# A change to a kernel

A Trainium2 kernel in raw Bass. Each change is traced through the code before it is run; then its result is given, and at the end why.

## The inputs

From the reference program:

~~~python
D_MODEL = 1024
BATCH = 1
SEQ = 512
DEPTH = 1
HG_HEADS = 4
HG_HEAD_K = 128
HG_HEAD_V = 128
HG_KEY = HG_HEADS * HG_HEAD_K
HG_VAL = HG_HEADS * HG_HEAD_V
GLA_HEADS = 4
GLA_HEAD_K = 64
GLA_HEAD_V = 128
GLA_KEY = GLA_HEADS * GLA_HEAD_K
GLA_VAL = GLA_HEADS * GLA_HEAD_V
GLA_GATE_RANK = 16
GLA_GATE_NORMALIZER = 16.0
MIX_WIDTH = HG_VAL + GLA_VAL
IN_SPLITS = (HG_KEY, HG_KEY, HG_VAL, HG_VAL, GLA_KEY, GLA_KEY, GLA_VAL, GLA_GATE_RANK, GLA_VAL)
IN_WIDTH = sum(IN_SPLITS)
CHUNK = 64
PEER_HEADS = 8
PEER_N_KEYS = 128
PEER_N_EXPERTS = PEER_N_KEYS * PEER_N_KEYS
PEER_QUERY_DIM = 256
PEER_HALF = PEER_QUERY_DIM // 2
PEER_TOPK = 16
PEER_BLOCK = 128
EPS = 1e-6
D_MIX = D_MODEL
HEAD_DIM = 64
RET_WIDTH = D_MIX // 2
SB_WIDTH = D_MIX - RET_WIDTH
N_RET_HEADS = RET_WIDTH // HEAD_DIM
N_SB_HEADS = SB_WIDTH // HEAD_DIM
RET_CHUNK = 128
SB_BLOCK = 128
ROPE_BASE = 10000.0
IN_COLS = 4 * RET_WIDTH + 3 * SB_WIDTH
N_KEYS = 128
N_EXPERTS = N_KEYS * N_KEYS
def setup_inputs(seed=0):
    out = dict(first_inputs(seed))
    for name, value in second_inputs(seed + 1).items():
        if name != "x":
            out[name + "_2"] = value
    return out
def setup_inputs(seed=0):
    import zlib
    import numpy as np
    out = dict(_drawn_inputs(seed))
    spreads = {}
    factors = {'hg_lower_logits': 3.486,
     'hg_norm_g': 2.736,
     'sb_q_gain_2': 2.977,
     'sb_k_gain_2': 3.081,
     'gla_norm_g': 3.164,
     'norm2_g': 2.691}
    for name, (base, spread) in spreads.items():
        noise = np.random.default_rng([zlib.crc32(name.encode()), seed]).standard_normal(out[name].shape)
        drawn = base * np.exp(spread * noise) if base else spread * noise
        out[name] = __import__('jax').numpy.asarray(drawn.astype(out[name].dtype))
    for name, factor in factors.items():
        out[name] = (out[name] * factor).astype(out[name].dtype)
    return out
~~~

## The kernel

This version passes the check below. Parts that the changes do not touch are left out, as marked.

~~~python
from contextlib import ExitStack
import numpy as np
import concourse.bass as bass
from concourse import mybir
F32 = mybir.dt.float32
U32 = mybir.dt.uint32
I32 = mybir.dt.int32
ALU = mybir.AluOpType
ACT = mybir.ActivationFunctionType
AX_X = mybir.AxisListType.X
P = 128
D = 1024
KC = D // P
SEQ = 512
NT = SEQ // P
SEC = 512
CHUNK = 64
NCH = SEQ // CHUNK
EPS = 1e-6
NH, TOPK, NKEY = 8, 16, 128
SLOTS = NH * TOPK
RING = 4
GATHERED = (0, 1)
DENSE = (2, 3)
ND = len(DENSE) * P
QUARTERS = 4
QA = NKEY // QUARTERS
BODIES = NH
BLOCKS = QA // BODIES
UV = 4
BATCH = 4
BATCHES = ND // BATCH // BODIES
STEP_GROUPS = len(GATHERED) * (NH * TOPK // RING) // (QUARTERS * BODIES)
AHEAD = 4
GROUPS = SLOTS // RING
IN_TILE = (64, 32, 16, 8, 4, 2, 1)
NLEV = len(IN_TILE) + 1
NEG = -3.0e38
TWO_PI = 6.283185307179586
ROUND = 12582912.0
# ... lines 41 to 59 left out
def by_scalar(batch):
    return batch % 4 != 3
class Chain:
    def __init__(self, eng, sem):
        self.eng, self.sem, self.n = eng, sem, 0
    def restart(self):
        self.eng.sem_clear(self.sem)
        self.n = 0
    def __call__(self, ins, lag=0):
        self.n += 1
        ins.then_inc(self.sem, 1)
        if self.n > lag:
            self.eng.wait_ge(self.sem, self.n - lag)
class Seen:
    def __init__(self, eng):
        self.eng, self.n = eng, {}
    def next(self, sem, by=1):
        self.n[sem.name] = self.n.get(sem.name, 0) + by
        self.eng.wait_ge(sem, self.n[sem.name])
def build(nc, a, out, mod_dram, two_pi):
    with ExitStack() as ctx:
        def sb(name, cols, dt=F32):
            return ctx.enter_context(nc.sbuf_tensor(name, [P, cols], dt))[:, :]
        def sem(name):
            return ctx.enter_context(nc.semaphore(name))
        psum = ctx.enter_context(nc.psum_tensor("psum", [P, 8 * 512], F32))[:, :]
        ps = [psum[:, n * 512:(n + 1) * 512] for n in range(8)]
        x = sb("x", NT * D).rearrange("p (t d) -> p t d", t=NT)
        hn = sb("hn", NT * D).rearrange("p (t d) -> p t d", t=NT)
# ... lines 89 to 93 left out
        modm = sb("mod", 6 * D)
        mod = modm.rearrange("p (r d) -> p r d", r=6)
        rows = sb("rows", 3 * D).rearrange("p (r d) -> p r d", r=3)
        tmp = sb("tmp", 12 * 256)
        srow = sb("srow", 1024)
# ... lines 99 to 101 left out
        def part(base, at_kib, kib, dt=F32):
            v = base[:, int(at_kib * 256):int((at_kib + kib) * 256)]
            return v if dt == F32 else v.bitcast(dt)
# ... lines 105 to 109 left out
        NQK = len(IN_TILE) + 2
# ... lines 111 to 134 left out
        gates = [part(big, 32 - 32 * b, 32) for b in range(2)]
        ub = [part(modm, 4 * b, 4).rearrange("p (k n) -> p k n", k=KC) for b in range(UV)]
        vb = [rows[:, 0, :], rows[:, 1, :], srow, part(tmp, 0, 4)]
        zero_row = modm[0:1, 4096:4608]
        iaT, nibT, gT = [hT[:, n, 0:ND] for n in range(3)]
        zg = [hT[:, 3 + n, 0:ND] for n in range(4)]
        ga = [hT[:, 7, b * 128:(b + 1) * 128].rearrange("p (t a) -> p t a", t=BATCH) for b in range(2)]
        hits = [part(lev_, 2 * b, 2) for b in range(2)]
        y = ysum = part(tmp, 8, 4)
        bv = [part(tmp, 0.5 * t, 0.5) for t in range(NT)]
        bp = [part(tmp, 2 + 0.5 * t, 0.5, U32) for t in range(NT)]
        pai = part(modm, 17, 0.5, U32)
        paf, ia, ib, idf = [part(modm, 17.5 + 0.5 * n, 0.5) for n in range(4)]
        idx = part(tmp, 4, 2, U32)
        gate = part(tmp, 6, 2)
        rqT, rkT, sqT, skT = [part(big, 8 * n, 8).rearrange("p (g n) -> p g n", g=4) for n in range(4)]
        rv = part(big, 32, 8).rearrange("p (t n) -> p t n", t=NT)
        sv = part(big, 40, 8).rearrange("p (t n) -> p t n", t=NT)
        rg = part(big, 48, 8).rearrange("p (t n) -> p t n", t=NT)
        dec = [part(big, 56 + 2 * b, 2) for b in range(2)]
        sin = part(big, 60, 0.5).rearrange("p (t n) -> p t n", t=NT)
        nsin = part(big, 60.5, 0.5).rearrange("p (t n) -> p t n", t=NT)
        cos = part(big, 61, 0.5).rearrange("p (t n) -> p t n", t=NT)
        ang = part(big, 61.5, 0.5).rearrange("p (t n) -> p t n", t=NT)
        turn = part(big, 62, 0.5).rearrange("p (t n) -> p t n", t=NT)
        rt = [part(tmp, 2 * n, 2) for n in range(2)]
        sq = part(tmp, 4, 2)
        t3 = part(tmp, 6, 2)
        ab = [part(tmp, 2 * n, 2) for n in range(2)]
        stay = [part(big, 8 * n, 8).rearrange("p (j n) -> p j n", j=NT) for n in range(2)]
        scr = part(tmp, 8, 4)
        pos = small[:, 200:204].bitcast(I32)
        posf = small[:, 204:208]
        freq = small[:, 208:240]
        iota = small[:, 240:256]
        ss = small[:, 0:32]
        var = small[:, 32:64]
        std = small[:, 64:96]
        rs = small[:, 96:128]
        nt_ = small[:, 128:160]
        a8, g8, c8 = [small[:, n:n + RING] for n in (160, 168, 176)]
        i8 = [small[:, 184 + 8 * b:184 + 8 * b + RING].bitcast(U32) for b in range(2)]
        ccol = sb("ccol", 64)
# ... lines 178 to 183 left out
        sticks = lev_[:, 0:3 * P].rearrange("p (m n) -> p m n", m=3)
        ada_b = [srow[0:1, 512:1024], tmp[0:1, 8 * 256:10 * 256]]
        mod_row = [rows[0:1, 2, 0:SEC], tmp[0:1, 10 * 256:12 * 256]]
        ones = sb("ones", P)
        c_top, c_dve, c_act, c_pool = sem("choice_step"), sem("dve_step"), sem("act_step"), sem("pool_step")
# ... lines 189 to 191 left out
        keys_in = sem("keys_landed")
        row_in = sem("rows_landed")
        w_landed = [sem(f"w_landed{s}") for s in range(2)]
        dec_in = [sem(f"decay_landed{s}") for s in range(2)]
# ... lines 196 to 199 left out
        tr_free = [sem(f"transposed_read{b}") for b in range(2)]
        src_ready = sem("to_transpose")
        ss_done = sem("squares_ready")
        var_ready = sem("variance_ready")
        std_ready = sem("deviation_ready")
        act_to_dve = sem("act_to_dve")
        dve_to_act = sem("dve_to_act")
        x_ready = sem("x_ready")
        ex_sub = sem("exponents_ready")
# ... lines 209 to 215 left out
        pv_done = sem("values_summed")
        pv_used = sem("values_read")
        low_done = sem("low_rank_done")
        low_copied = sem("low_rank_copied")
        low_used = sem("low_rank_read")
        sc_done = sem("keys_scored")
        sc_used = sem("key_scores_copied")
        top_ready = sem("experts_chosen")
        u_in = [sem(f"u_landed{b}") for b in range(RING)]
        v_in = [sem(f"v_landed{b}") for b in range(RING)]
        u_free, v_free = sem("u_slots_free"), sem("v_slots_free")
        act_in, act_out, c8_ready = sem("gelu_wanted"), sem("gelu_ready"), sem("weights_of_group_ready")
        ada_done = sem("modulation_done")
        ada_copied = sem("modulation_copied")
        ada_stored = sem("modulation_stored")
        mod_in = sem("modulation_landed")
        z_done = sem("sticks_scored")
        z_used = sem("sticks_read")
        ln_ready = sem("softplus_ready")
        sp_ready = sem("stays_ready")
        ar_done = sem("stick_logs_summed")
        w_exp = sem("weights_raised")
        wt_ready = sem("weights_ready")
        picks_ready = sem("dense_picks_ready")
        picks_turned = sem("dense_picks_turned")
        picks_copied = sem("dense_picks_copied")
        all_chosen = sem("all_experts_chosen")
        ub_in = [sem(f"u_block_landed{b}") for b in range(UV)]
# ... lines 244 to 251 left out
        def cols(w, k):
            return [(w, s * SEC) for s in range(k)]
# ... lines 254 to 260 left out
        before = [sum(outputs[:n]) for n in range(len(order) + 1)]
# ... lines 262 to 267 left out
        def _(sp):
            def load_section(n):
                w, at = order[n]
                if n >= 2:
                    if n - 2 in ada_at:
                        sp.wait_ge(ada_done, ada_at.index(n - 2) + 1)
                    else:
                        sp.wait_ge(pj_done, before[n - 1])
                sp.dma_start(wsec[n % 2], w[:, at:at + SEC].rearrange("(k p) n -> p k n", p=P)).then_inc(w_landed[n % 2], 16)
            def expert_blocks(layer):
                sp.wait_ge(all_chosen, layer + 1)
                with sp.Fori(0, NKEY // UV) as i:
                    for b in range(UV):
                        at = layer * NKEY + AHEAD + 1 - UV + b
                        sp.wait_ge(blk_done, i * UV + at)
                        sp.dma_start(ub[b], layer_uT[layer][:, bass.ds(i * (UV * D) + b * D, D)]
                                     .rearrange("p (k n) -> p k n", k=KC)).then_inc(ub_in[b], 16)
                        sp.wait_ge(blk_summed, i * UV + at)
                        sp.dma_start(vb[b], layer_v[layer][bass.ds(i * (UV * P) + b * P, P), :]).then_inc(vb_in[b], 16)
            for t in range(NT):
                sp.dma_start(x[:, t, :], a["x"][t * P:(t + 1) * P, :]).then_inc(x_in, 16)
            sp.dma_start(rows[:, 0, :], a["norm1_g"].partition_broadcast(P)).then_inc(row_in, 16)
            sp.dma_start(ident, a["c_ident"]).then_inc(cst_in, 16)
            sp.dma_start(levels, a["c_levels"]).then_inc(cst_in, 16)
# ... lines 292 to 297 left out
            with nc.allow_non_contiguous_dma(reason="a few hundred values, one to a partition"):
# ... lines 299 to 301 left out
                sp.dma_start(pos, a["positions_2"].rearrange("(t p) -> p t", p=P)).then_inc(cst_in, 16)
            sp.dma_start(srow[:, 0:128], a["hg_norm_g"].partition_broadcast(P)).then_inc(cst_in, 16)
            sp.dma_start(srow[:, 128:256], a["gla_norm_g"].partition_broadcast(P)).then_inc(cst_in, 16)
            sp.dma_start(rows[:, 1, :], a["norm2_g"].partition_broadcast(P)).then_inc(row_in, 16)
            def modulation(n):
                if n:
                    sp.wait_ge(ada_done, n)
                sp.dma_start(ada_b[n // NH], a["ada_b_2"][None, n * SEC:(n + 1) * SEC]).then_inc(ada_row_in, 16)
                if ada_at[n] + 2 < 25:
                    load_section(ada_at[n] + 2)
                sp.wait_ge(ada_copied, n + 1)
                sp.dma_start(mod_dram[:, n * SEC:(n + 1) * SEC], mod_row[n // NH]).then_inc(ada_stored, 16)
            for n in range(9):
                load_section(n)
            sp.wait_ge(low_done, 2)
            for n in range(NH):
                modulation(n)
            sp.wait_ge(pv_used, 8)
            sp.wait_ge(ada_stored, 16 * NH)
            sp.dma_start(keysT, layer_keys[0].rearrange("d (m n) -> d m n", m=16)).then_inc(keys_in, 16)
            sp.dma_start(rows[:, 2, :], a["norm_f_g"].partition_broadcast(P)).then_inc(keys_in, 16)
            for n in range(17, 23):
                load_section(n)
            sp.wait_ge(src_ready, 2 * NT)
            for n in range(NH, 12):
                modulation(n)
            sp.wait_ge(ada_stored, 16 * 12)
            expert_blocks(0)
            sp.wait_ge(dense_done, 1)
            sp.wait_ge(v_free, RING + len(GATHERED) * SLOTS)
            sp.dma_start(modm, mod_dram[0, :].partition_broadcast(P)).then_inc(mod_in, 16)
            load_section(25)
            load_section(26)
            sp.wait_ge(src_ready, 3 * NT)
            sp.dma_start(rows[:, 0, :], a["norm1_gain_2"].partition_broadcast(P)).then_inc(row_in, 16)
            sp.dma_start(rows[:, 1, :], a["norm2_gain_2"].partition_broadcast(P)).then_inc(row_in, 16)
            sp.dma_start(srow[:, 0:512], a["ret_norm_gain_2"].partition_broadcast(P)).then_inc(row_in, 16)
            sp.dma_start(srow[:, 512:576], a["sb_q_gain_2"].partition_broadcast(P)).then_inc(row_in, 16)
            sp.dma_start(srow[:, 576:640], a["sb_k_gain_2"].partition_broadcast(P)).then_inc(row_in, 16)
            sp.dma_start(srow[:, 640:704], a["sb_out_gain_2"].partition_broadcast(P)).then_inc(row_in, 16)
            sp.dma_start(lev_[:, 0:3 * P], a["c_sticks"]).then_inc(row_in, 16)
            for n in range(27, 32):
                load_section(n)
            for h in range(8):
                if h >= 2:
                    sp.wait_ge(wt_ready, NT * (h - 1))
                else:
# ... lines 349 to 351 left out
            load_section(33)
            sp.wait_ge(pv_used, 8 + 16)
            sp.dma_start(keysT, layer_keys[1].rearrange("d (m n) -> d m n", m=16)).then_inc(keys_in, 16)
            for n in range(34, 38):
# ... lines 356 to 365 left out
            def next_bank():
                n = n_out[0]
                n_out[0] += 1
                if n >= 2:
                    pe.wait_ge(pj_free[n % 2], n // 2)
                return ps[n % 2]
            def section():
                n = n_sec[0]
                n_sec[0] += 1
                pe.wait_ge(w_landed[n % 2], 16 * (n // 2 + 1))
                return wsec[n % 2]
            def project_tokens():
                w = section()
                for t in range(NT):
                    bank = next_bank()
                    for k in range(KC):
                        last = nc.tensor.matmul(bank, hT[:, k, t * P:(t + 1) * P], w[:, k, :], start=k == 0, stop=k == KC - 1)
                    last.then_inc(pj_done, 1)
            def project_columns():
                w = section()
                for c in range(SEC // P):
                    bank = next_bank()
                    for k in range(KC):
                        last = nc.tensor.matmul(bank, w[:, k, c * P:(c + 1) * P], hT[:, k, :], start=k == 0, stop=k == KC - 1)
                    last.then_inc(pj_done, 1)
            def transpose4(blocks):
                n = n_tr[0]
                n_tr[0] += 1
                if n >= 2:
                    pe.wait_ge(tr_free[n % 2], n // 2)
                for b, s in enumerate(blocks):
                    last = nc.tensor.transpose(ps[2 + n % 2][:, b * P:(b + 1) * P], s, ident)
                last.then_inc(tr_done, 1)
            def transposes_read():
                for b in range(2):
                    pe.wait_ge(tr_free[b], n_tr[0] // 2)
            def transpose_tokens():
                for t in range(NT):
                    seen.next(src_ready)
                    for b in range(2):
                        transpose4([hn[:, t, (4 * b + c) * P:(4 * b + c + 1) * P] for c in range(4)])
                transposes_read()
            def queries(layer):
                pe.wait_ge(keys_in, 16 * (2 + layer))
                def scores_of(m):
                    n = n_out[0] - 1 if m < 15 else n_out[0]
                    n -= 1
                    pe.wait_ge(pj_free[n % 2], n // 2 + 1)
                    if m >= 4:
                        pe.wait_ge(sc_used, 16 * layer + m - 3)
                    for t in range(NT):
                        last = nc.tensor.matmul(ps[4 + m % 4][:, t * P:(t + 1) * P], qst[m % 2][:, t * P:(t + 1) * P],
                                                keysT[:, m, :], start=True, stop=True)
                    last.then_inc(sc_done, 1)
# ... lines 420 to 438 left out
                def held(s, value):
                    pe.wait_ge(picks_copied, turned)
                    pe.wait_ge(s, value)
# ... lines 442 to 457 left out
                def block_in(e, i):
                    at = layer * NKEY + e
                    held(ub_in[e % UV], i * (BLOCKS // UV * 16) + (16 * (at // UV) + 16))
                    held(blk_gelu, i * BLOCKS + (at + AHEAD - 1))
                    for k in range(KC):
                        last = nc.tensor.matmul(ps[4 + e % 2][:, 0:ND], ub[e % UV][:, k, :], hT[:, k, ND:SEQ],
                                                start=k == 0, stop=k == KC - 1)
                    last.then_inc(blk_done, 1)
                def block_out(e, i):
                    at = layer * NKEY + e
                    held(vb_in[e % UV], i * (BLOCKS // UV * 16) + (16 * (at // UV) + 16))
                    held(blk_ready, i * BLOCKS + (at + 1))
                    for n in range(len(DENSE)):
                        for c in range(2):
                            last = nc.tensor.matmul(y_dense[n][:, c * 512:(c + 1) * 512], zg[e % 4][:, n * P:(n + 1) * P],
                                                    vb[e % UV][:, c * 512:(c + 1) * 512], start=False, stop=False)
                    last.then_inc(blk_summed, 1)
# ... lines 475 to 482 left out
                def step_(q, i, last_step=False):
                    for j in range(BLOCKS):
                        e = q * QA + j
                        if not (last_step and j >= BLOCKS - 2):
                            block_in(e + 2, i)
                        block_out(e, i)
                        if q + 1 < QUARTERS:
                            spread_batch(q + 1, i, 2 * j)
                            spread_batch(q + 1, i, 2 * j + 1)
# ... lines 492 to 540 left out
            def values(h, st, v_of, width, first=False):
                if not first:
                    seen.next(pv_used)
                for t in range(NT):
                    for j in range(t + 1):
                        last = nc.tensor.matmul(ps[0][:, t * width:(t + 1) * width], st[:, j, t * P:(t + 1) * P], v_of(j),
                                                start=j == 0, stop=j == t)
                last.then_inc(pv_done, 1)
            def values1(h):
                pe.wait_ge(st_ready, (h + 1) * NT)
                pe.wait_ge(far_copied, h + 1)
                m, c = (0, h) if h < 4 else (1, h - 4)
                values(h, st1[h % 2], lambda j: v1[:, m, j, c * P:(c + 1) * P], P, first=h == 0)
            def modulation(n):
                if n in (0, NH):
                    pe.wait_ge(pj_free[1], n_out[0] // 2)
                w = section()
                if n >= 1:
                    pe.wait_ge(ada_copied, n)
                for k in range(KC):
                    nc.tensor.matmul(ps[1][0:1, :], ccol[:, KC + k:KC + k + 1], w[:, k, :], start=k == 0, stop=False)
                seen.next(ada_row_in, 16)
                nc.tensor.matmul(ps[1][0:1, :], ones[0:1, 0:1], ada_b[n // NH], start=False, stop=True).then_inc(ada_done, 1)
# ... lines 564 to 584 left out
            def project_and_turn():
                w = section()
                for t in range(NT):
                    bank = next_bank()
                    for k in range(KC):
                        last = nc.tensor.matmul(bank, hT[:, k, t * P:(t + 1) * P], w[:, k, :], start=k == 0, stop=k == KC - 1)
                    last.then_inc(pj_done, 1)
                    if t:
                        turn_one()
                turn_one()
            n_turn = [0]
            def turn_one():
                r = rt[n_turn[0] % 2]
                n_turn[0] += 1
                seen.next(src_ready)
                transpose4([r[:, c * P:(c + 1) * P] for c in range(4)])
# ... lines 601 to 623 left out
            def score(h, j, bank, start, stop):
                prt = heads[h % 2]
                return nc.tensor.matmul(bank[:, 0:SEQ - j * P], skT[prt, h // 2, j * P:(j + 1) * P],
                                        sqT[prt, h // 2, j * P:SEQ], start=start, stop=stop)
# ... lines 628 to 656 left out
        def _(act):
            seen, step, steps = Seen(act), Chain(act, c_act), Chain(act, c_spread)
            n_out, n_tr = [0], [0]
            def projected():
                n = n_out[0]
                n_out[0] += 1
                act.wait_ge(pj_done, n + 1)
                return ps[n % 2], pj_free[n % 2]
            def skip(k):
                n_out[0] += k
            def turned(dst):
                n = n_tr[0]
                n_tr[0] += 1
                act.wait_ge(tr_done, n + 1)
                nc.scalar.activation(dst, ps[2 + n % 2].rearrange("p (c n) -> p c n", c=4), ACT.Copy).then_inc(tr_free[n % 2], 1)
            def turn_tokens():
                for t in range(NT):
                    for b in range(2):
                        turned(hT[:, 4 * b:4 * b + 4, t * P:(t + 1) * P])
            def root(n):
                seen.next(var_ready)
                nc.scalar.activation(std[:, 0:n], var[:, 0:n], ACT.Sqrt).then_inc(std_ready, 1)
            def squares(t):
                nc.scalar.activation(hn[:, t, :], x[:, t, :], ACT.Square, accum_out=ss[:, t:t + 1]).then_inc(ss_done, 1)
            def head_out(h, width, at, done):
                act.wait_ge(pv_done, done)
                nc.scalar.activation(hn[:, :, at + h * width:at + (h + 1) * width],
                                     ps[0][:, 0:NT * width].rearrange("p (t n) -> p t n", t=NT), ACT.Copy).then_inc(pv_used, 1)
            for t in range(NT):
                act.wait_ge(x_in, 16 * NT)
# ... lines 687 to 725 left out
            def modulation(n):
                act.wait_ge(ada_done, n + 1)
                if n:
                    act.wait_ge(ada_stored, 16 * n)
                nc.scalar.activation(mod_row[n // NH], ps[1][0:1, :], ACT.Copy).then_inc(ada_copied, 1)
# ... lines 731 to 744 left out
                        act.wait_ge(pv_done, h - 1)
                    st = st1[h % 2]
                    nc.scalar.activation(st[:, 0:2, 256:512], ps[2].rearrange("p (j n) -> p j n", j=2), ACT.Copy)
                    nc.scalar.activation(st[:, 0, P:2 * P], ps[3][:, 0:P], ACT.Copy)
                    nc.scalar.activation(st[:, 2, 3 * P:4 * P], ps[3][:, P:2 * P], ACT.Copy).then_inc(far_copied, 1)
                    if h >= 1:
                        head_out(h - 1, P, 0, h)
                    h += 1
            modulation(7)
            head_out(7, P, 0, 8)
            act.wait_ge(pv_used, 8)
            def squares_of_heads(n):
                for t in range(NT):
                    if n == 16:
                        seen.next(dve_to_act)
                    nc.scalar.activation(scr, hn[:, t, :], ACT.Square).then_inc(ss_done, 1)
                    root(n)
            def mixed_to_queries(layer):
                turn_tokens()
                skip(2 * NT)
                for t in range(NT):
                    n = n_out[0] - NT + t
                    act.wait_ge(pj_free[n % 2], n // 2 + 1)
                    squares(t)
                root(NT)
                turn_tokens()
            squares_of_heads(8)
            mixed_to_queries(0)
            def queries(layer):
                for m in range(16):
                    bank, free = projected()
                    if m >= 2:
                        act.wait_ge(sc_done, 16 * layer + m - 1)
                    nc.scalar.activation(qst[m % 2], bank, ACT.Copy).then_inc(free, 1)
            def gate_exp(t):
                seen.next(dve_to_act)
                nc.scalar.activation(gate[:, t * SLOTS:(t + 1) * SLOTS], gate[:, t * SLOTS:(t + 1) * SLOTS], ACT.Exp)\
                    .then_inc(act_to_dve, 1)
# ... lines 783 to 792 left out
                def held(s, value):
                    act.wait_ge(picks_copied, layer + 1)
                    act.wait_ge(s, value)
                def step_picks(q, i):
                    steps.restart()
                    steps(nc.scalar.activation(picks[:, 2, :], nibT[:, bass.ds(i * (BATCH * BATCHES), BATCH * BATCHES)], ACT.Copy))
# ... lines 799 to 812 left out
                def block_gelu(e, i):
                    at = layer * NKEY + e
                    held(blk_summed, i * BLOCKS + (at + 1))
                    held(blk_done, i * BLOCKS + (at + AHEAD + 1))
                    nc.scalar.activation(zg[e % 4], ps[4 + e % 2][:, 0:ND], ACT.Gelu).then_inc(blk_gelu, 1)
                def group_gelu(g, i):
                    act.wait_ge(act_in, i * STEP_GROUPS + (g + 1))
                    nc.scalar.activation(g8, a8, ACT.Gelu).then_inc(act_out, 1)
# ... lines 821 to 828 left out
                def step_(q, i, last_step=False):
                    if q + 1 < QUARTERS:
                        step_picks(q + 1, i)
                    for j in range(BLOCKS):
                        e = q * QA + j
                        if not (last_step and j >= BLOCKS - 2):
                            block_gelu(e + 2, i)
                        if q + 1 < QUARTERS:
                            spread_batch(q + 1, i, 2 * j)
                            spread_batch(q + 1, i, 2 * j + 1)
                        if j % 2 == 0:
                            group_gelu((layer * QUARTERS + q) * BODIES * STEP_GROUPS + j // 2, i)
# ... lines 841 to 876 left out
            for t in range(NT):
                bank, free = projected()
                nc.scalar.activation(rg[:, t, :], bank, ACT.Silu).then_inc(free, 1)
            for dst in (sqT, skT):
                for t in range(NT):
                    bank, free = projected()
                    nc.scalar.activation(sq, bank, ACT.Square).then_inc(ss_done, 1)
                    root(8)
                    if t:
# ... lines 886 to 913 left out
            head_out(7, 64, 512, 8 + 8 + 8)
            act.wait_ge(pv_used, 8 + 16)
            squares_of_heads(16)
            mixed_to_queries(1)
# ... lines 918 to 920 left out
        def _(dve):
            seen, step, chosen, spreads = Seen(dve), Chain(dve, c_dve), Chain(dve, c_top), Chain(dve, c_picks)
            n_out = [0]
            tt, ts, stt = nc.vector.tensor_tensor, nc.vector.tensor_scalar, nc.vector.scalar_tensor_tensor
            def spread(v, shape):
                while len(v.shape) < len(shape):
                    v = v.unsqueeze(len(v.shape))
                return v.to_broadcast(shape)
            def projected():
                n = n_out[0]
                n_out[0] += 1
                dve.wait_ge(pj_done, n + 1)
                return ps[n % 2], pj_free[n % 2], n // 2 + 1
            def skip(k):
                n_out[0] += k
            def rstd(n, count):
                ts(var[:, 0:n], ss[:, 0:n], 1.0 / count, EPS, ALU.mult, ALU.add).then_inc(var_ready, 1)
                seen.next(var_ready)
                seen.next(std_ready)
                step(nc.vector.reciprocal(rs[:, 0:n], std[:, 0:n]))
                step(tt(nt_[:, 0:n], rs[:, 0:n], rs[:, 0:n], ALU.mult))
                step(tt(nt_[:, 0:n], nt_[:, 0:n], var[:, 0:n], ALU.mult))
                step(ts(nt_[:, 0:n], nt_[:, 0:n], -0.5, 1.5, ALU.mult, ALU.add))
                step(tt(rs[:, 0:n], rs[:, 0:n], nt_[:, 0:n], ALU.mult))
            def normed(gain, shift=None):
                seen.next(ss_done, NT)
                rstd(NT, D)
                for t in range(NT):
                    last = stt(hn[:, t, :], x[:, t, :], rs[:, t:t + 1], gain, ALU.mult, ALU.mult)
                    if shift is not None:
                        step(last)
                        last = tt(hn[:, t, :], hn[:, t, :], shift, ALU.add)
                    last.then_inc(src_ready, 1)
            step(nc.vector.memset(ones, 1.0))
            dve.wait_ge(row_in, 32)
            normed(rows[:, 0, :])
            seen.next(act_to_dve)
            dve.wait_ge(cst_in, 16 * 14)
            step(tt(lb3[:, 2, :], lb3[:, 0, :], lb3[:, 1, :], ALU.max))
            step(tt(lb3[:, 0, :], lb3[:, 0, :], lb3[:, 2, :], ALU.subtract))
            tt(lb3[:, 1, :], lb3[:, 1, :], lb3[:, 2, :], ALU.subtract).then_inc(dve_to_act, 1)
            seen.next(act_to_dve)
            step(tt(lb3[:, 4, :], lb3[:, 4, :], lb3[:, 3, :], ALU.add))
# ... lines 964 to 967 left out
            for c in range(4):
                n = 4 + c
                dve.wait_ge(pj_free[n % 2], n // 2 + 1)
                step(ts(cum[:, c, :], kT[:, c, :], lb3[:, 5, c:c + 1], lb3[:, 4, c:c + 1], ALU.mult, ALU.add))
                ts(kT[:, c, :], cum[:, c, :], -1.0, 1.0, ALU.mult, ALU.add).then_inc(dve_to_act, 1)
            for c in range(4):
                seen.next(act_to_dve)
                step(nc.vector.tensor_tensor_scan(cum[:, c, :], reset, qk[c], 0.0, ALU.mult, ALU.add))
            for c in range(2):
                dve.wait_ge(low_done, 2)
                ts(cum[:, 4 + c, :], ps[5 + c], bg[:, c:c + 1], None, ALU.add).then_inc(dve_to_act, 1)
            for c in range(2):
                seen.next(act_to_dve)
# ... lines 981 to 985 left out
            T = tot.rearrange("p (g m c) -> p (g m) c", g=6, c=4)
# ... lines 987 to 1001 left out
            FAR = (64, 128, 256)
            spans = (256, 128) + IN_TILE
            assert len(spans) == NQK and spans[2] == 64
            def halves(v, s):
                w = v.rearrange("p (m r s) -> p m r s", r=2, s=s)
                return w[:, :, 0, :], w[:, :, 1, :]
# ... lines 1008 to 1025 left out
            def decayed(g, l, e):
                seen.next(ex_done)
                (ee, eo), (qe, qo) = halves(e, spans[l]), halves(qk[l], spans[l])
                tt(qe, ee, halves(kT[:, g, :], spans[l])[0], ALU.mult)
                tt(qo, eo, halves(qT[:, g, :], spans[l])[1], ALU.mult).then_inc(qk_ready, 1)
            h = 0
            for g in range(6):
# ... lines 1033 to 1040 left out
                for _ in range(1 if g < 4 else 2):
                    for t in range(NT):
# ... lines 1043 to 1048 left out
                            dve.wait_ge(st_ready, n)
                        tt(mk, psum[:, b * 512:(b + 2) * 512], levels, ALU.mult).then_inc(lev_used, 1)
                        dve.wait_ge(lev_used, n + 1)
                        nc.vector.tensor_reduce(st1[h % 2][:, t, t * P:(t + 1) * P], mk.rearrange("p (l i) -> p i l", l=NLEV),
                                                AX_X, ALU.add).then_inc(st_ready, 1)
                    h += 1
            def by_head(v, n, width):
                return v.rearrange("p (h n) -> p h n", n=width), [P, n, width]
            dve.wait_ge(pv_used, 8)
            for t in range(NT):
                hv, shape = by_head(hn[:, t, :], 8, P)
                seen.next(ss_done)
                step(nc.vector.tensor_reduce(ss[:, 0:8], by_head(scr, 8, P)[0], AX_X, ALU.add))
                rstd(8, P)
                step(tt(hv, hv, spread(rs[:, 0:8], shape), ALU.mult))
                for m in range(2):
                    half = hn[:, t, m * 512:(m + 1) * 512]
                    g = srow[:, m * P:(m + 1) * P].unsqueeze(1).to_broadcast([P, 4, P])
                    step(tt(by_head(half, 4, P)[0], by_head(half, 4, P)[0], g, ALU.mult))
                    last = tt(half, half, sg1[:, m, t, :], ALU.mult)
                last.then_inc(src_ready, 1)
            skip(24)
            assert n_out[0] == before[7], (n_out, before[7])
            for s in range(2):
                for t in range(NT):
                    bank, free, _ = projected()
                    xs = x[:, t, s * SEC:(s + 1) * SEC]
                    tt(xs, xs, bank, ALU.add).then_inc(free, 1)
            normed(rows[:, 1, :])
            def peer(layer):
                skip(16)
# ... lines 1080 to 1095 left out
                def step_picks(q, i):
                    spreads.restart()
                    spreads(nc.vector.tensor_copy(picks[:, 0, :], iaT[:, bass.ds(i * (BATCH * BATCHES), BATCH * BATCHES)]))
                    if q == 0:
                        spreads(nc.vector.tensor_copy(picks[:, 3, :], nibT[:, bass.ds(i * (BATCH * BATCHES), BATCH * BATCHES)]))
                    spreads(nc.vector.tensor_copy(picks[:, 1, :], gT[:, bass.ds(i * (BATCH * BATCHES), BATCH * BATCHES)]))
# ... lines 1102 to 1119 left out
                        def between():
                            b = next(batches, None)
                            if b is not None:
                                spread_batch(0, h + n * (BODIES // 2), b, not by_scalar(b))
# ... lines 1124 to 1128 left out
                def weigh_block(q, j, i):
                    at = layer * NKEY + q * QA + j
                    dve.wait_ge(blk_gelu, i * BLOCKS + (at + AHEAD + 1))
                    z = zg[j % 4]
                    tt(z, z, gates[q % 2][:, bass.ds(i * (BLOCKS * ND) + j * ND, ND)], ALU.mult).then_inc(blk_ready, 1)
# ... lines 1134 to 1144 left out
                            def meanwhile(j):
                                weigh_block(q, j, i)
                                if q + 1 < QUARTERS:
                                    spread_batch(q + 1, i, 2 * j)
                                    spread_batch(q + 1, i, 2 * j + 1)
# ... lines 1150 to 1156 left out
            def top16(step, rows_, between):
# ... lines 1158 to 1170 left out
                between()
            def head_experts(t, h, step, between=lambda: None):
                step(nc.vector.tensor_copy(stage.rearrange("p s n -> p (s n)"), s_all[:, bass.ds(h * 512 + t * 2048, 512)]))
                between()
# ... lines 1175 to 1188 left out
            def dve_all(step):
                step.eng.wait_ge(step.sem, step.n)
            def numbers_and_gates(t):
# ... lines 1192 to 1196 left out
                gt3 = gt.rearrange("p (h k) -> p h k", k=TOPK)
                nc.vector.tensor_copy(gt, bv[t]).then_inc(dve_to_act, 1)
                for m, dst in ((0, ia), (1, ib)):
                    if m == 0:
# ... lines 1201 to 1214 left out
            def group(layer, t, at, i, meanwhile):
                base = (layer * len(GATHERED) + t) * GROUPS + at
                for b in range(RING):
                    dve.wait_ge(u_in[b], i * (16 * STEP_GROUPS) + 16 * (base + 1))
                    nc.vector.tensor_tensor_reduce(out=ur[b], in0=ur[b], in1=hn[:, t, :], scale=1.0, scalar=0.0,
                                                   op0=ALU.mult, op1=ALU.add, accum_out=a8[:, b:b + 1])\
                        .then_inc(u_free, 1)
# ... lines 1222 to 1228 left out
                for b in range(RING):
                    dve.wait_ge(v_in[b], i * (16 * STEP_GROUPS) + 16 * (base + 1))
                    stt(y, vr[b], c8[:, b:b + 1], y, ALU.mult, ALU.add).then_inc(v_free, 1)
                    dve.wait_ge(v_free, i * (RING * STEP_GROUPS) + (RING * (base + 1) + b + 1))
            def finish_tile(layer, t, y):
                if layer == 0:
                    tt(x[:, t, :], x[:, t, :], y, ALU.add).then_inc(x_ready, 1)
                    dve.wait_ge(x_ready, t + 1)
                    seen.next(ss_done)
                    if t:
                        step(nc.vector.tensor_copy(ss[:, 0:1], ss[:, t:t + 1]))
                    rstd(1, D)
                    step(stt(x[:, t, :], x[:, t, :], rs[:, 0:1], rows[:, 2, :], ALU.mult, ALU.mult))
                else:
                    step(tt(ysum, y, mod[:, 5, :], ALU.mult))
                    tt(x[:, t, :], x[:, t, :], ysum, ALU.add).then_inc(out_ready, 1)
                    dve.wait_ge(out_ready, t + 1)
            dve.sem_inc(u_free, RING)
            dve.sem_inc(v_free, RING)
            peer(0)
            dve.sem_inc(dve_to_act, 1)
            dve.wait_ge(row_in, 16 * 9)
            dve.wait_ge(mod_in, 16)
            step(stt(rows[:, 0, :], mod[:, 1, :], 1.0, rows[:, 0, :], ALU.add, ALU.mult))
            step(stt(rows[:, 1, :], mod[:, 4, :], 1.0, rows[:, 1, :], ALU.add, ALU.mult))
            step(ts(srow[:, 512:576], srow[:, 512:576], 64 ** -0.5, None, ALU.mult))
            normed(rows[:, 0, :], mod[:, 0, :])
            step(nc.vector.tensor_copy(posf, pos))
            for t in range(NT):
                step(ts(ang[:, t, :], freq, posf[:, t:t + 1], None, ALU.mult))
            step(ts(turn, ang, 1.0 / TWO_PI, ROUND, ALU.mult, ALU.add))
            step(ts(turn, turn, -ROUND, None, ALU.add))
            for c in two_pi:
                step(stt(ang, turn, -c, ang, ALU.mult, ALU.add))
            ts(ang, ang, 3.1415925, -3.1415925, ALU.min, ALU.max).then_inc(dve_to_act, 1)
            seen.next(act_to_dve)
            step(ts(nsin, sin, -1.0, None, ALU.mult))
            seen.next(act_to_dve)
            step(tt(cos, cos, cos, ALU.mult))
            step(ts(cos, cos, -2.0, 1.0, ALU.mult, ALU.add))
            n_rt = 0
            for m in range(2):
                for t in range(NT):
                    bank, free, count = projected()
                    if n_rt >= 2:
                        dve.wait_ge(tr_done, 32 + n_rt - 1)
                    dve.wait_ge(src_ready, 4 * NT + n_rt)
                    r = rt[n_rt % 2]
                    n_rt += 1
                    r4, b4, t4 = [v.rearrange("p (h r n) -> p h r n", h=8, r=2) for v in (r, bank, t3)]
                    tt(r4, b4, cos[:, t, :].unsqueeze(1).unsqueeze(1).to_broadcast([P, 8, 2, 32]), ALU.mult)
                    tt(t4[:, :, 0, :], b4[:, :, 1, :], nsin[:, t, :].unsqueeze(1).to_broadcast([P, 8, 32]), ALU.mult)
                    tt(t4[:, :, 1, :], b4[:, :, 0, :], sin[:, t, :].unsqueeze(1).to_broadcast([P, 8, 32]), ALU.mult)\
                        .then_inc(free, 1)
                    dve.wait_ge(free, count)
                    tt(r, r, t3, ALU.add).then_inc(src_ready, 1)
            skip(2 * NT)
            for m in range(2):
                for t in range(NT):
                    bank, free, count = projected()
                    seen.next(ss_done)
                    step(nc.vector.tensor_reduce(ss[:, 0:8], by_head(sq, 8, 64)[0], AX_X, ALU.add))
                    rstd(8, 64)
                    dve.wait_ge(tr_done, 32 + n_rt - 1)
                    dve.wait_ge(src_ready, 4 * NT + n_rt)
                    r = rt[n_rt % 2]
                    n_rt += 1
                    r3, shape = by_head(r, 8, 64)
                    tt(r3, by_head(bank, 8, 64)[0], spread(rs[:, 0:8], shape), ALU.mult).then_inc(free, 1)
                    dve.wait_ge(free, count)
                    g = srow[:, 512 + 64 * m:576 + 64 * m].unsqueeze(1).to_broadcast(shape)
                    tt(r3, r3, g, ALU.mult).then_inc(src_ready, 1)
            skip(NT)
            for h in range(8):
                dve.wait_ge(dec_in[h % 2], 16 * (h // 2 + 1))
                if h >= 2:
                    dve.wait_ge(pv_done, 8 + h - 1)
                for j in range(NT):
                    n = h * NT + j
                    dve.wait_ge(z_done, n + 1)
                    wd = SEQ - j * P
                    tt(st1[h % 2][:, j, j * P:SEQ], ps[4 + n % 4][:, 0:wd], dec[h % 2][:, 0:wd], ALU.mult).then_inc(wt_ready, 1)
            for n in range(8 * NT + 1):
                if n < 8 * NT:
                    h, j = n // NT, NT - 1 - n % NT
                    wd = SEQ - j * P
                    dve.wait_ge(ln_ready, n + 1)
                    if j == NT - 1:
                        if h >= 2:
                            dve.wait_ge(ar_done, NT * (h - 1))
                        else:
                            dve.wait_ge(z_done, 8 * NT + 1)
                    sv_ = stay[h % 2][:, j, j * P:SEQ]
                    stt(sv_, ps[4 + n % 2][:, 0:wd], 0.0, ab[n % 2][:, 0:wd], ALU.max, ALU.add).then_inc(z_used, 1)
                    dve.wait_ge(z_used, n + 1)
                    sv_ = stay[h % 2][:, j, j * P:(j + 1) * P]
                    tt(sv_, sv_, sticks[:, 2, :], ALU.mult).then_inc(sp_ready, 1)
                if n >= 1:
                    h, j = (n - 1) // NT, NT - 1 - (n - 1) % NT
                    dve.wait_ge(w_exp, n)
                    wv = st1[h % 2][:, j, j * P:(j + 1) * P]
                    tt(wv, wv, sticks[:, 2, :], ALU.mult).then_inc(wt_ready, 1)
            dve.wait_ge(pv_used, 8 + 16)
            for t in range(NT):
                hv, shape = by_head(hn[:, t, :], 16, 64)
                rv_, rshape = by_head(hn[:, t, 0:512], 8, 64)
                step(nc.vector.tensor_reduce(ss[:, 16:24], rv_, AX_X, ALU.add))
                step(ts(ss[:, 16:24], ss[:, 16:24], 1.0 / 64, None, ALU.mult))
                tt(rv_, rv_, spread(ss[:, 16:24], rshape), ALU.subtract).then_inc(dve_to_act, 1)
                seen.next(ss_done)
                step(nc.vector.tensor_reduce(ss[:, 0:16], by_head(scr, 16, 64)[0], AX_X, ALU.add))
                rstd(16, 64)
                step(tt(hv, hv, spread(rs[:, 0:16], shape), ALU.mult))
                step(tt(hn[:, t, 0:512], hn[:, t, 0:512], srow[:, 0:512], ALU.mult))
                tt(hn[:, t, 0:512], hn[:, t, 0:512], rg[:, t, :], ALU.mult)
                sh, sshape = by_head(hn[:, t, 512:1024], 8, 64)
                tt(sh, sh, srow[:, 640:704].unsqueeze(1).to_broadcast(sshape), ALU.mult).then_inc(src_ready, 1)
            for s in range(2):
                for t in range(NT):
                    bank, free, count = projected()
                    cs = slice(s * SEC, (s + 1) * SEC)
                    step(tt(t3, bank, mod[:, 2, cs], ALU.mult))
                    tt(x[:, t, cs], x[:, t, cs], t3, ALU.add).then_inc(free, 1)
                    dve.wait_ge(free, count)
            normed(rows[:, 1, :], mod[:, 3, :])
            peer(1)
        @block.gpsimd
# ... lines 1356 to 1377 left out
_INPUTS = ["x", "norm1_g", "w_in", "hg_lower_logits", "hg_norm_g", "gla_w_gate_up", "gla_b_gate", "gla_norm_g", "w_out",
# ... lines 1379 to 1381 left out
def kernel(**inputs):
# ... lines 1383 to 1397 left out
    aps = {k: nc.dram_tensor(f"in_{k}", v.shape, mybir.dt.from_np(v.dtype), kind="ExternalInput").ap() for k, v in data.items()}
    out = nc.dram_tensor("out_y", (SEQ, D), F32, kind="ExternalOutput").ap()
    mod_dram = nc.dram_tensor("modulation", (1, 6 * D), F32, kind="Internal").ap()
# ... lines 1401 to 1404 left out
~~~

## The check

Each version is built for the chip and then run in the instruction-level simulator with its race detector on. The run must end, and the outputs must be finite and agree with the reference within bounds. A version can fail by a data race, a semaphore race, a deadlock, NaN or inf, wrong values, a read of memory that it has not written, or a refusal by the build. The simulator fills memory that was never written with NaN and refuses most reads of bytes that still belong to an earlier tile. The race detector takes semaphore waits and drains, with what follows from them, as order. Queue order serves between TensorE's matmuls and transposes, except in the row-tile case below; on another engine it does not order a compute instruction's write after an earlier compute instruction's read, whatever the distance. It also counts as data races, when nothing orders them, two engines on one PSUM bank and 32-partition quadrant, reads included; two matmuls from different row tiles of one tiling mode into one bank and quadrant; and two Pool instructions in which different Q7 cores both read or both write the same 16 partitions, the cores being counted from each operand's start partition. A wait on an engine's compute instruction covers its earlier compute instructions. Most reads of SBUF or PSUM bytes last written under another tensor's name are refused, padding included.

## Change 1, to the kernel above

~~~diff
--- before.py
+++ after.py
@@ -162,7 +162,7 @@
         t3 = part(tmp, 6, 2)
         ab = [part(tmp, 2 * n, 2) for n in range(2)]
         stay = [part(big, 8 * n, 8).rearrange("p (j n) -> p j n", j=NT) for n in range(2)]
-        scr = part(tmp, 8, 4)
+        scr = [part(tmp, 8 - 4 * b, 4) for b in range(2)]
         pos = small[:, 200:204].bitcast(I32)
         posf = small[:, 204:208]
         freq = small[:, 208:240]
@@ -328,12 +328,12 @@
             sp.wait_ge(ada_stored, 16 * 12)
             expert_blocks(0)
             sp.wait_ge(dense_done, 1)
+            sp.dma_start(modm[:, 0:2 * D], mod_dram[0, 0:2 * D].partition_broadcast(P)).then_inc(mod_in, 16)
+            sp.dma_start(rows[:, 0, :], a["norm1_gain_2"].partition_broadcast(P)).then_inc(row_in, 16)
             sp.wait_ge(v_free, RING + len(GATHERED) * SLOTS)
-            sp.dma_start(modm, mod_dram[0, :].partition_broadcast(P)).then_inc(mod_in, 16)
             load_section(25)
             load_section(26)
-            sp.wait_ge(src_ready, 3 * NT)
-            sp.dma_start(rows[:, 0, :], a["norm1_gain_2"].partition_broadcast(P)).then_inc(row_in, 16)
+            sp.dma_start(modm[:, 2 * D:], mod_dram[0, 2 * D:].partition_broadcast(P)).then_inc(mod_in, 16)
             sp.dma_start(rows[:, 1, :], a["norm2_gain_2"].partition_broadcast(P)).then_inc(row_in, 16)
             sp.dma_start(srow[:, 0:512], a["ret_norm_gain_2"].partition_broadcast(P)).then_inc(row_in, 16)
             sp.dma_start(srow[:, 512:576], a["sb_q_gain_2"].partition_broadcast(P)).then_inc(row_in, 16)
@@ -754,11 +754,13 @@
             head_out(7, P, 0, 8)
             act.wait_ge(pv_used, 8)
             def squares_of_heads(n):
-                for t in range(NT):
-                    if n == 16:
-                        seen.next(dve_to_act)
-                    nc.scalar.activation(scr, hn[:, t, :], ACT.Square).then_inc(ss_done, 1)
-                    root(n)
+                for t in range(NT + 1):
+                    if t < NT:
+                        if n == 16:
+                            seen.next(dve_to_act)
+                        nc.scalar.activation(scr[t % 2], hn[:, t, :], ACT.Square).then_inc(ss_done, 1)
+                    if t:
+                        root(n)
             def mixed_to_queries(layer):
                 turn_tokens()
                 skip(2 * NT)
@@ -1058,7 +1060,7 @@
             for t in range(NT):
                 hv, shape = by_head(hn[:, t, :], 8, P)
                 seen.next(ss_done)
-                step(nc.vector.tensor_reduce(ss[:, 0:8], by_head(scr, 8, P)[0], AX_X, ALU.add))
+                step(nc.vector.tensor_reduce(ss[:, 0:8], by_head(scr[t % 2], 8, P)[0], AX_X, ALU.add))
                 rstd(8, P)
                 step(tt(hv, hv, spread(rs[:, 0:8], shape), ALU.mult))
                 for m in range(2):
@@ -1247,11 +1249,9 @@
             dve.sem_inc(v_free, RING)
             peer(0)
             dve.sem_inc(dve_to_act, 1)
-            dve.wait_ge(row_in, 16 * 9)
+            dve.wait_ge(row_in, 16 * 3)
             dve.wait_ge(mod_in, 16)
             step(stt(rows[:, 0, :], mod[:, 1, :], 1.0, rows[:, 0, :], ALU.add, ALU.mult))
-            step(stt(rows[:, 1, :], mod[:, 4, :], 1.0, rows[:, 1, :], ALU.add, ALU.mult))
-            step(ts(srow[:, 512:576], srow[:, 512:576], 64 ** -0.5, None, ALU.mult))
             normed(rows[:, 0, :], mod[:, 0, :])
             step(nc.vector.tensor_copy(posf, pos))
             for t in range(NT):
@@ -1265,6 +1265,10 @@
             step(ts(nsin, sin, -1.0, None, ALU.mult))
             seen.next(act_to_dve)
             step(tt(cos, cos, cos, ALU.mult))
+            dve.wait_ge(row_in, 16 * 9)
+            dve.wait_ge(mod_in, 32)
+            step(stt(rows[:, 1, :], mod[:, 4, :], 1.0, rows[:, 1, :], ALU.add, ALU.mult))
+            step(ts(srow[:, 512:576], srow[:, 512:576], 64 ** -0.5, None, ALU.mult))
             step(ts(cos, cos, -2.0, 1.0, ALU.mult, ALU.add))
             n_rt = 0
             for m in range(2):
@@ -1308,7 +1312,16 @@
                     dve.wait_ge(z_done, n + 1)
                     wd = SEQ - j * P
                     tt(st1[h % 2][:, j, j * P:SEQ], ps[4 + n % 4][:, 0:wd], dec[h % 2][:, 0:wd], ALU.mult).then_inc(wt_ready, 1)
+            def centred(t):
+                rv_, rshape = by_head(hn[:, t, 0:512], 8, 64)
+                step(nc.vector.tensor_reduce(ss[:, 16:24], rv_, AX_X, ALU.add))
+                step(ts(ss[:, 16:24], ss[:, 16:24], 1.0 / 64, None, ALU.mult))
+                tt(rv_, rv_, spread(ss[:, 16:24], rshape), ALU.subtract).then_inc(dve_to_act, 1)
+                step(tt(rg[:, t, :], rg[:, t, :], srow[:, 0:512], ALU.mult))
             for n in range(8 * NT + 1):
+                if n % 8 == 5:
+                    dve.wait_ge(pv_used, 8 + 8)
+                    centred(n // 8)
                 if n < 8 * NT:
                     h, j = n // NT, NT - 1 - n % NT
                     wd = SEQ - j * P
@@ -1331,15 +1344,10 @@
             dve.wait_ge(pv_used, 8 + 16)
             for t in range(NT):
                 hv, shape = by_head(hn[:, t, :], 16, 64)
-                rv_, rshape = by_head(hn[:, t, 0:512], 8, 64)
-                step(nc.vector.tensor_reduce(ss[:, 16:24], rv_, AX_X, ALU.add))
-                step(ts(ss[:, 16:24], ss[:, 16:24], 1.0 / 64, None, ALU.mult))
-                tt(rv_, rv_, spread(ss[:, 16:24], rshape), ALU.subtract).then_inc(dve_to_act, 1)
                 seen.next(ss_done)
-                step(nc.vector.tensor_reduce(ss[:, 0:16], by_head(scr, 16, 64)[0], AX_X, ALU.add))
+                step(nc.vector.tensor_reduce(ss[:, 0:16], by_head(scr[t % 2], 16, 64)[0], AX_X, ALU.add))
                 rstd(16, 64)
                 step(tt(hv, hv, spread(rs[:, 0:16], shape), ALU.mult))
-                step(tt(hn[:, t, 0:512], hn[:, t, 0:512], srow[:, 0:512], ALU.mult))
                 tt(hn[:, t, 0:512], hn[:, t, 0:512], rg[:, t, :], ALU.mult)
                 sh, sshape = by_head(hn[:, t, 512:1024], 8, 64)
                 tt(sh, sh, srow[:, 640:704].unsqueeze(1).to_broadcast(sshape), ALU.mult).then_inc(src_ready, 1)
~~~

### Trace

1. The diff, hunk by hunk.
 - `scr` becomes two 4 KiB buffers in `tmp`: bytes 8–12 KiB and 4–8 KiB.
 - SP loads `modm[:, 0:2 * D]` (`mod_in`) and `rows[:, 0, :]` (`row_in`) right after `dense_done`. The rest of `modm` goes after `v_free` on `mod_in`, and the `src_ready` wait is dropped.
 - ACT `squares_of_heads` runs one square ahead of `root`.
 - DVE's first-layer reduce reads `scr[t % 2]`.
 - DVE waits `row_in` 48 and `mod_in` 16, then later 144 and 32; the row 1 and `srow` scalings move down.
 - `centred(t)` runs inside the stick loop, on `hn`, `ss[:, 16:24]`, `rg`, `dve_to_act`.
 - The final head loop loses the centring and the gain multiply.

2. `scr` space and aliases. `part(tmp, 8 - 4 * b, 4)` gives 8–12 KiB and 4–8 KiB of the 12 KiB `tmp`, in bounds. The new half overlays `idx`, `gate`, `sq` and `t3`.
 - In layer two the last `sq` read is DVE's reduce in the query/key loop. It precedes DVE's `pv_used` waits, and ACT reaches the squares after consuming later DVE signals.
 - `t3` is written in the output projection, after DVE has itself reduced `scr[1]` for t=3.
 - `idx` and `gate` of layer one are written in `peer(0)`, after the squares.
 - Any first-mixer use of 4–8 KiB rests on left-out lines (the declarations) and is not guessed at.

3. Does the square of t=2 overwrite `scr[0]` before DVE has reduced it? ACT order is square 0, square 1, root for 0, square 2, root for 1, square 3, root for 2, root for 3. DVE reduces `scr[0]`, completes it through `step`, then issues the `var_ready` increment in `rstd`. The ACT root for 0 waits on that increment before square 2 is issued. Square 3 is likewise behind the second `var_ready`. `seen.next(var_ready)` orders both reuses.

4. Does running ahead confuse `ss_done`? Both increments come from ACT, a strict FIFO engine by the Trainium skill's account of queue depths, so DVE's k-th wait is met by the k-th square. Square t+1 reads `hn[:, t+1, :]` while DVE scales tile t, so the bytes differ, and DVE touches tile t+1 only after its own `seen.next(ss_done)`.

5. `centred` trips. `n % 8 == 5` holds at n = 5, 13, 21, 29 of 0..32, giving t = 0, 1, 2, 3, and four `dve_to_act` increments. ACT takes four in `squares_of_heads(16)`, one per tile. DVE's increments between the angle signal and the tail are only these, so the count is kept.
 - `pv_used` 16 is 8 first-mixer heads plus 8 retention heads, whose copies fill `hn[:, :, 0:512]`. Stick heads write 512 and up.
 - `rg` is written by ACT Silu before those copies, so a later ACT increment covers it. `srow[:, 0:512]` is covered by the `row_in` 144 wait passed earlier.
 - Subtraction and the `rg` multiply: the `step` on the latter covers the former before `ss[:, 16:24]` is rewritten.

6. Can DVE at n=5 wait for ever on `pv_used` 16? By n=4 DVE has given all 32 retention `wt_ready` increments and five `sp_ready`. Retention head 7 needs only those from DVE. Stick head 0's values need `pv_used` 16 through `seen.next(pv_used)`, so the ACT copy of retention head 7 comes before stick head 0's output. Its exact place in ACT's stick sequence is in left-out lines; nothing printed forms a cycle.

7. Early DMA into `modm` 0–8 KiB and `rows[:, 0, :]`. Those bytes are `ub[0]`, `ub[1]` and `vb[0]`, used by the dense blocks. `dense_done` is incremented in left-out code, but its name and place put it after the blocks. `zero_row` is at 16 KiB and `pai` at 17 KiB, both beyond the early piece. The dropped `src_ready` 12 was already reached by the three token passes before `peer(0)` finished choosing experts.

8. Now `mod_in`. Before, one DMA gave 16 and the wait was for 16. After, two DMAs increment it:
 `sp.dma_start(modm[:, 0:2 * D], ...).then_inc(mod_in, 16)` and
 `sp.dma_start(modm[:, 2 * D:], ...).then_inc(mod_in, 16)`.
 DVE waits `dve.wait_ge(mod_in, 16)` and then reads `mod[:, 1, :]`. Which increments can make 16? The question is whether the second DMA can be in flight before that wait is met by the first. Between them SP waits only `v_free` 4 + 256 = 260, and whatever `load_section(25)` and `load_section(26)` wait for.
 - `v_free` reaches 260 inside the last gathered group of layer one, which is before DVE arrives at its `mod_in` wait. It comes from DVE but does not depend on `mod_in`.
 - `load_section(25)` and `(26)` wait for sections 23 and 24 to have been consumed. Neither can depend on DVE's later wait in the second layer. Here a dependence of those two sections' consumption on it would deadlock, because SP's wait for `ada_stored` 16 * 12, ahead of the first `modm` DMA, already needs both consumed.
 So SP issues the second `modm` DMA with no proof that the first has landed.

9. Does issue order on SP's queue save it? The Trainium skill's DMA page says a DMA's +16 is made of per-engine increments, and that completion is not FIFO per issuing engine. It also warns that two in-flight DMAs sharing a semaphore can let a wait pass early, with later completions filling the count. Eight increments of the first and eight of the second make 16 while half of the first's partitions are stale. The section loads between may make this unlikely in time, but supply no semaphore order.

10. The same test on `row_in`. Two earlier loads (`norm1_g`, `norm2_g`) give 32, already awaited by DVE. `norm1_gain_2` takes it to 48, and DVE now waits `16 * 3`. After it SP issues `norm2_gain_2`, the three `srow` loads with `sb_out_gain_2` among them, and `c_sticks`, six more on `row_in`, with no wait on `row_in` in between. So 48 too can be met by 32 plus a mix. The old wait, 16 * 9 = 144, was the sum of all nine and could be met only by all. The later waits, 144 and 32, are totals and remain sound.

11. The other moved arithmetic: `rows[:, 1, :]` and `srow[:, 512:576]` are scaled after 144 and 32 and before their readers, the query/key gains and the last `normed`. All operands are fp32 in SBUF and legal on VectorE.

12. Weighing. The arithmetic, the double buffer and the early centring close on printed lines. The partial waits `dve.wait_ge(mod_in, 16)` and `dve.wait_ge(row_in, 16 * 3)` do not: each shares a semaphore with later DMAs that nothing orders behind it. That holds on every schedule as an ordering fault, though the values would probably come out right. The possible left-out conflicts in steps 2 and 6 rank below it. The forecast is a semaphore race, met first at DVE's `row_in` or `mod_in` wait after `peer(0)`.

Verdict before the run: it fails with a semaphore race (chance of passing: 10 in 100).

### Result

The version failed with a semaphore race.

~~~text
SemaphoreRace: DVE (I-9897) waits for semaphore $109 rows_landed >= 48, which can be met by SP (I-250) (incremented it to 48) and also by SP (I-262) (incremented it to 144): on hardware the wait may pass after either.
~~~

## Trying a fix

Step 10 found it: `$109 rows_landed >= 48` is `dve.wait_ge(row_in, 16 * 3)`, and SP's I-262, reaching 144, is among the six unordered later loads. Step 8 gives the twin on `mod_in`. SP must see 48 and 16 before issuing more; that needs no new semaphore.

~~~diff
--- before.py
+++ after.py
@@ -334,4 +334,6 @@
             load_section(25)
             load_section(26)
+            sp.wait_ge(mod_in, 16)
+            sp.wait_ge(row_in, 16 * 3)
             sp.dma_start(modm[:, 2 * D:], mod_dram[0, 2 * D:].partition_broadcast(P)).then_inc(mod_in, 16)
             sp.dma_start(rows[:, 1, :], a["norm2_gain_2"].partition_broadcast(P)).then_inc(row_in, 16)
~~~

Every later increment of `mod_in` and `row_in` is now ordered after the ones that DVE's waits for 16 and 48 count. The totals 32 and 144 do not change. SP waits only for its own loads, already issued, so no cycle forms. What remains is a fault that the first one hid: an alias of `modm`, `rows` or `tmp` in left-out lines, or ACT's order around `pv_used` 16. The printed lines make these unlikely. Chance of passing: 83 in 100.

The patched version passed the check.

The run confirms that no race is left in the check; the version was not run on a chip. The patch cures the fault: the later increments are ordered after those that DVE's 48 and 16 count. It gives up the overlap of SP's remaining modulation, gain and stick loads with unfinished early loads. A separate semaphore for the early loads would keep it. No run tested the `mod_in` wait alone.

## Why change 1 failed

The rule, from the message and the Trainium skill's DMA page: a wait for part of the sum of DMAs in flight together does not show that the first has landed. Before the change both waits were totals: 144 needed all nine row loads, and 16 was the only load of the modulation.

The same page reports stale reads measured on trn2 from two in-flight DMAs sharing a semaphore, so a chip could read stale gain or modulation rows. The section loads between may make that unlikely here; how long SP waits for `v_free` rests on left-out lines.

The trace in hindsight. The trace's forecast was right. Step 10 decided it, with step 9 supplying the DMA rule. One false count, in step 10: "the three `srow` loads with `sb_out_gain_2` among them". The lines load `ret_norm_gain_2`, `sb_q_gain_2`, `sb_k_gain_2` and `sb_out_gain_2`, which is four. With `norm2_gain_2` and `c_sticks` they make the six it states, so 144 stands.

Step 8's fault on `mod_in` is not in the message; the patched version orders that pair too.

The patched version keeps the double `scr`, `centred` and the early loads, so its pass settles for the simulator the doubts of steps 2, 6 and 7, which rested partly on left-out lines.

To carry over. When a change makes a wait on a shared DMA semaphore ask for less than the total issued, check whether a later DMA on that semaphore can be issued before the counted ones have landed. If it can, order the later DMA after that wait, make the issuing engine wait for the early count first, or give the early loads their own semaphore and wait for its total.
